# A change to a kernel

A Trainium2 kernel in raw Bass. Each change is traced through the code before it is run; then its result is given, and at the end why.

## The inputs

From the reference program:

~~~python
D_MODEL = 2048
BATCH = 1
SEQ = 256
DEPTH = 1
BRANCH_W = D_MODEL // 2
N_BRANCHES = 3
CONV_A_WIDTH = 31
ATT_PATTERNS = ((128, 1), (512, 4), (2048, 16))
ATT_GROUPS = len(ATT_PATTERNS)
ATT_HEADS = 8
ATT_HEAD_DIM = BRANCH_W // ATT_HEADS
ATT_W = ATT_GROUPS * ATT_HEADS * ATT_HEAD_DIM
ATT_BLOCK = 128
CONV_C_WIDTH = 3
OFF_Q = 2 * BRANCH_W
OFF_K = OFF_Q + ATT_W
OFF_V = OFF_K + ATT_W
OFF_C = OFF_V + ATT_W
OFF_G = OFF_C + 3 * BRANCH_W
N_IN = OFF_G + N_BRANCHES * D_MODEL
MOE_EXPERTS = 64
MOE_TOPK = 8
MOE_GROUPS = 8
MOE_TOPK_GROUPS = 4
MOE_FFN = D_MODEL // 8
MOE_SHARED_FFN = MOE_FFN
MOE_ROUTED_SCALE = 2.5
MOE_BLOCK = 128
LN_EPS = 1e-5
NEG_INF = -1e30
kernel_name = "hybrid_gated_conformer_dilated_shortconv_moe"
_drawn_inputs = setup_inputs
def setup_inputs(seed: int = 0) -> dict:
    key = jax.random.key(seed)
    ks = jax.random.split(key, 21)
    L, D, F = DEPTH, D_MODEL, MOE_FFN
    beta = (8.0 * DEPTH) ** -0.25
    def nrm(k, shape, scale):
        return jax.random.normal(k, shape, jnp.float32) * scale
    return {
        "x": nrm(ks[0], (BATCH, SEQ, D), 1.0),
        "w_in": nrm(ks[1], (L, D, N_IN), D ** -0.5),
        "conv_a_w": nrm(ks[2], (L, CONV_A_WIDTH, BRANCH_W), CONV_A_WIDTH ** -0.5),
        "conv_a_b": nrm(ks[3], (L, BRANCH_W), 0.01),
        "ln_a_g": 1.0 + nrm(ks[4], (L, BRANCH_W), 0.01),
        "ln_a_b": nrm(ks[5], (L, BRANCH_W), 0.01),
        "conv_c_w": nrm(ks[6], (L, CONV_C_WIDTH, BRANCH_W), CONV_C_WIDTH ** -0.5),
        "w_branch": nrm(ks[7], (L, N_BRANCHES, BRANCH_W, D), BRANCH_W ** -0.5),
        "w_out": nrm(ks[8], (L, D, D), D ** -0.5 * beta),
        "ln1_g": 1.0 + nrm(ks[9], (L, D), 0.01),
        "ln1_b": nrm(ks[10], (L, D), 0.01),
        "router_w": nrm(ks[11], (L, D, MOE_EXPERTS), D ** -0.5),
        "router_bias": nrm(ks[12], (L, MOE_EXPERTS), 0.01),
        "w_gate": nrm(ks[13], (L, MOE_EXPERTS, D, F), D ** -0.5),
        "w_up": nrm(ks[14], (L, MOE_EXPERTS, D, F), D ** -0.5),
        "w_down": nrm(ks[15], (L, MOE_EXPERTS, F, D), F ** -0.5 * beta),
        "ws_gate": nrm(ks[16], (L, D, MOE_SHARED_FFN), D ** -0.5),
        "ws_up": nrm(ks[17], (L, D, MOE_SHARED_FFN), D ** -0.5),
        "ws_down": nrm(ks[18], (L, MOE_SHARED_FFN, D), MOE_SHARED_FFN ** -0.5 * beta),
        "ln2_g": 1.0 + nrm(ks[19], (L, D), 0.01),
        "ln2_b": nrm(ks[20], (L, D), 0.01),
    }
def setup_inputs(seed=0):
    import zlib
    import numpy as np
    out = dict(_drawn_inputs(seed))
    spreads = {}
    factors = {'conv_a_b': 3.419, 'ln_a_g': 4.488, 'ln_a_b': 10.77, 'ln2_g': 33.893, 'ln2_b': 33.377}
    for name, (base, spread) in spreads.items():
        noise = np.random.default_rng([zlib.crc32(name.encode()), seed]).standard_normal(out[name].shape)
        drawn = base * np.exp(spread * noise) if base else spread * noise
        out[name] = __import__('jax').numpy.asarray(drawn.astype(out[name].dtype))
    for name, factor in factors.items():
        out[name] = (out[name] * factor).astype(out[name].dtype)
    return out
~~~

## The kernel

This version passes the check below. Parts that the changes do not touch are left out, as marked.

~~~python
from contextlib import ExitStack
import concourse.bass as bass
from concourse import mybir
P = 128
F32 = mybir.dt.float32
F32R = mybir.dt.float32r
I32 = mybir.dt.int32
U32 = mybir.dt.uint32
ACT = mybir.ActivationFunctionType
ALU = mybir.AluOpType
AX_X = mybir.AxisListType.X
KB = 1024
N_GROUPS_ATT = 3
# ... lines 14 to 25 left out
RING = 6
# ... lines 27 to 29 left out
        self.ring = j % 4
        self.bank = j % 2
        self.half = j % 2
        self.raw = (j // 2) % 2
        self.raw_count = base // 4 + (length // 4) * i + j // 4 + 1
        self.bank_count = base // 2 + (length // 2) * i + j // 2
        self.first = isinstance(i, int) and base + length * i + j < 4
        self.first_bank = isinstance(i, int) and base + length * i + j < 2
def build(nc, x, w_in, conv_a_w, conv_a_b, ln_a_g, ln_a_b, conv_c_w, w_branch, w_out, ln1_g, ln1_b,
          router_w, router_bias, w_gate, w_up, w_down, ws_gate, ws_up, ws_down, ln2_g, ln2_b, out):
    DEPTH, D, N_IN = w_in.shape
    assert DEPTH == 1
    TOK = x.shape[1]
    TT = TOK // P
    KT = D // P
    C = conv_a_w.shape[2]
    CT = C // P
    TAPS_A = conv_a_w.shape[1]
    TAPS_C = conv_c_w.shape[1]
    HEADS = CT
# ... lines 50 to 57 left out
    ALPHA = float((2.0 * DEPTH) ** 0.25)
# ... lines 59 to 61 left out
    MAX_JOBS = TOK * TOPK // SLOTS
    N_PAR = TAPS_A + 3 + TAPS_C
    HALF = HEADS // 2
    assert TT == 2 and KT == 16 and CT == 8 and FT == 2
    ctx = ExitStack()
    with ctx:
        base0 = -(-nc.sbuf_base // 32) * 32
        def at(name, shape, dt, kb):
            return nc.alloc_sbuf_tensor_at(name, shape, dt, offset=base0 + int(kb * KB))
# ... lines 71 to 80 stand in the diff
        dist_mod = at("dist_mod", [P, 2, 2 * P], I32, 149)
        q_k = at("q_k", [P, 2 * N_GROUPS_ATT, HALF, TOK], F32, 128)
# ... lines 83 to 90 stand in the diff
        att_p = [at(f"att_p{r}", [P, N_GROUPS_ATT * 2 * P], F32, 180 + 3 * r) for r in range(2)]
        a_pad = at("a_pad", [P, CT, TAPS_A - 1 + TOK], F32, 188)
        c_pad = at("c_pad", [P, CT, TAPS_C - 1 + TOK], F32, 188)
        gated = [at(f"gated{r}", [P, 2, TOK], F32, 188 + 2 * r) for r in range(2)]
        p_t = [at("p_t0", [P, N_GROUPS_ATT, P], F32, 203), at("p_t1", [P, 2 * N_GROUPS_ATT, P], F32, 197)]
        mask = at("mask", [P, N_GROUPS_ATT, 2, P], F32, 200)
        a_sig = [at(f"a_sig{r}", [P, TOK], F32, 203 + r) for r in range(2)]
        a_sq = at("a_sq", [P, CT, TOK], F32, 197)
        gates = at("gates", [P, CT, TOK], F32, 197)
        par = at("par", [P, CT, N_PAR], F32, 205)
# ... lines 101 to 115 left out
        merged_hi = at("merged_hi", [P, KT, TOK], F32R, 96)
        merged_lo = at("merged_lo", [P, KT, TOK], F32R, 112)
# ... lines 118 to 120 left out
        ring = [at(f"ring{r}", [P, 2, 2048], F32, 16 * r) for r in range(RING)]
# ... lines 122 to 164 left out
        before = at("before", [P, P], F32, 205.75)
        ps_proj = [nc.alloc_psum_tensor(f"ps_proj{r}", [P, 512], F32) for r in range(2)]
        ps_s = [nc.alloc_psum_tensor(f"ps_s{r}", [P, 1024], F32) for r in range(2)]
        ps_t = nc.alloc_psum_tensor("ps_t", [P, 1024], F32)
        turn_ring = [ps_s[0][:, 0:512], ps_s[0][:, 512:1024]]
        x_ring = turn_ring + [ps_t[:, 0:512], ps_t[:, 512:1024]]
        turned_p = [ps_s[0][:, 512:1024], ps_t[:, 0:768]]
        attended = [ps_t[:, 768:768 + P], ps_t[:, 768 + P:768 + 2 * P]]
        y_bank = [ps_s[c // 2][:, c % 2 * 512:(c % 2 + 1) * 512] for c in range(4)]
        y_half = [ps_s[0], ps_s[1]]
        swing = [ps_t[:, 0:512], ps_t[:, 512:1024]]
        shared_bank = [ps_proj[0][:, :], ps_proj[1][:, :], swing[0], swing[1]]
# ... lines 177 to 188 left out
        sh_up_v = ws_up.rearrange("e (p t) f -> e p (t f)", p=P)
        sh_down_v = ws_down.rearrange("e (t p) c -> e p t c", p=P)
        s_x = [sem(f"s_x{tt}") for tt in range(TT)]
        s_par, s_const, s_residue, s_turned, s_xhi, s_xlo = map(sem, (
            "s_par", "s_const", "s_residue", "s_turned", "s_xhi", "s_xlo"))
        s_raw = [sem(f"s_raw{r}") for r in range(2)]
        s_hi, s_lo, s_mm = map(sem, ("s_hi", "s_lo", "s_mm"))
        s_ev = [sem(f"s_ev{r}") for r in range(2)]
        s_scored, s_masked, s_exp, s_norm, s_pturn, s_pt, s_av, s_att = map(sem, (
# ... lines 198 to 203 stand in the diff
            "s_xr", "s_lnp", "s_var", "s_std", "s_scaled"))
        s_hturn, s_tokact, s_tokdve, s_hhi, s_hlo, s_rw, s_logit, s_score, s_chosen, s_count, s_counted, s_tab, s_bias = map(
            sem, ("s_hturn", "s_tokact", "s_tokdve", "s_hhi", "s_hlo", "s_rw", "s_logit", "s_score", "s_chosen", "s_count",
                  "s_counted", "s_tab", "s_bias"))
        s_tokturn, s_shgu, s_shsig, s_shhid, s_shturn, s_shht, s_shd, s_shacc = map(sem, (
            "s_tokturn", "s_shgu", "s_shsig", "s_shhid", "s_shturn", "s_shht", "s_shd", "s_shacc"))
        s_w = [sem(f"s_w{r}") for r in range(RING)]
        s_jobw = [sem(f"s_jobw{r}") for r in range(RING)]
        s_unit, s_select, s_gathered, s_xt, s_wmm, s_slotw, s_gu, s_sig, s_hidden, s_hturned, s_ht = map(sem, (
            "s_unit", "s_select", "s_gathered", "s_xt", "s_wmm", "s_slotw", "s_gu", "s_sig", "s_hidden", "s_hturned", "s_ht"))
        s_spread, s_spreadt, s_down, s_yhi, s_ylo, s_comb, s_acc = map(sem, (
            "s_spread", "s_spreadt", "s_down", "s_yhi", "s_ylo", "s_comb", "s_acc"))
        s_ln2p, s_done, s_turned_par, s_par_t, s_jobs, s_jobsel = map(sem, (
            "s_ln2p", "s_done", "s_turned_par", "s_par_t", "s_jobs", "s_jobsel"))
        s_stats, s_centered = map(sem, ("s_stats", "s_centered"))
        s_out = [sem(f"s_out{tt}") for tt in range(TT)]
        s_shifted = [sem(f"s_shifted{tt}") for tt in range(TT)]
        s_pool, s_dve = map(sem, ("s_pool", "s_dve"))
        def seg(name, n, length, base):
            return {"name": name, "n": n, "len": length, "base": base, "unroll": name in ("aval", "cc")}
        segs, units = [], 0
        for name, n, length in (("qk0", 6, 4), ("v0", 3, 4), ("aval", CT // 4, 4), ("agate", CT // 4, 4),
                                ("qk1", 6, 4), ("v1", 3, 4), ("cc", CT // 4, 4), ("ch", CT // 4, 4),
                                ("cb", CT // 4, 4), ("gb", 6, 12), ("out", KT // 4, 4)):
# ... lines 228 to 231 left out
        def chunk(name, i, c):
            if name in ("qk0", "v0", "qk1", "v1"):
                first = {"qk": 0, "v0": 6, "v1": 6}[name if name in ("v0", "v1") else "qk"]
                col = OFF_Q + first * C + i * C + int(name[-1]) * (C // 2) + c * 256
            elif name == "aval":
                col = i * 512 + c * 256
            elif name == "agate":
                col = C + i * 512 + c * 256
            elif name in ("cb", "cc", "ch"):
                col = OFF_C + ("cb", "cc", "ch").index(name) * C + i * 512 + c * 256
            elif name == "gb" and c < 4:
                col = OFF_G + i * (D // 2) + c * 256
            elif name == "gb":
                return w_branch_v[:, bass.ds((i // 2) * CT, CT), bass.ds((i % 2) * (D // 2) + (c - 4) * 512, 512)]
            else:
                return w_out_v[:, :, bass.ds(i * 512 + c * 256, 256)]
            return w_in_v[:, :, bass.ds(col, 256)]
        def wide(name, j):
            return name == "gb" and j >= 8
        def raw_half(u, w):
            if w:
                return raw[u.raw][:, :].rearrange("p (t c) -> p t c", t=CT)[:, :, u.half * 256:u.half * 256 + 256]
            return raw[u.raw][:, :].rearrange("p (t c) -> p t c", t=KT)[:, :, u.half * P:u.half * P + P]
        def tiles(ring, u, w):
            return ring[:, u.ring, :].rearrange("p (t c) -> p t c", t=CT if w else KT)
        def by_pair(name):
# ... lines 258 to 265 stand in the diff
                def body(i, s=s, prev=prev):
                    for j in range(s["len"]):
                        u = Unit(s["base"], s["len"], i, j)
                        per_unit(s["name"], i, j, u)
                        if j >= 3:
                            evacuate(s["name"], i, j - 3, Unit(s["base"], s["len"], i, j - 3))
                        elif not (isinstance(i, int) and i == 0):
                            jj = s["len"] + j - 3
                            evacuate(s["name"], i - 1, jj, Unit(s["base"], s["len"], i - 1, jj))
                        elif prev is not None:
# ... lines 276 to 305 left out
        def evacuated(eng, name):
            for r in range(2):
                eng.wait_ge(s_ev[r], at_seg[name]["base"] // 2)
# ... lines 309 to 326 left out
        def _(sp):
            for tt in range(TT):
                sp.dma_start(x_rows[:, tt, :], x2[tt * P:(tt + 1) * P, :]).then_inc(s_x[tt], 16)
            for s in segs:
                def body(i, s=s):
                    for c in range(s["len"] // 2):
# ... lines 333 to 335 left out
                        if s["name"] == "gb" and c >= 4:
                            dst = raw[u.raw][:, :].rearrange("p (t c) -> p t c", t=CT)
                        else:
                            dst = raw[u.raw][:, :].rearrange("p (t c) -> p t c", t=KT)
                        sp.dma_start(dst, chunk(s["name"], i, c)).then_inc(s_raw[u.raw], 16)
# ... lines 341 to 347 left out
            sp.wait_ge(s_mm, units)
            sp.dma_start(ring[2][:, :, :], sh_down_v[0]).then_inc(s_w[2], 16)
# ... lines 350 to 375 left out
            for half in range(2):
                cols = slice(half * (D // 2), (half + 1) * (D // 2))
                sp.wait_ge(s_out[1], half + 1)
                sp.dma_start(out2[P:2 * P, cols], acc[:, 1, cols]).then_inc(s_done, 16)
            sp.wait_ge(s_done, 16 * 3)
        @block.gpsimd
        def _(pool):
            pool.memset(ident[:, :], 0.0).then_inc(s_pool, 1)
            pool.memset(ones[:, :], 1.0).then_inc(s_const, 1)
            pool.wait_ge(s_pool, pool_done(1))
            pool.affine_select(out=ident[:, :], in_=ident[:, :], compare_op=ALU.not_equal, fill=1.0, base=0,
                               pattern=[[-1, P]], channel_multiplier=1).then_inc(s_const, 1)
            pool.iota(dist[:, :], pattern=[[-1, 2 * P]], base=P, channel_multiplier=1).then_inc(s_const, 1)
            pool.memset(a_pad[:, :, 0:TAPS_A - 1], 0.0).then_inc(s_const, 1)
# ... lines 390 to 396 left out
            pool.affine_select(out=m, in_=m, compare_op=ALU.is_ge, fill=MASKED, base=0,
                               pattern=[[1, 2 * P]], channel_multiplier=-1).then_inc(s_const, 1)
            for j in range(CT):
                pool.wait_ge(s_asig, j + 1)
                row = a_pad[:, j, TAPS_A - 1:]
                pool.tensor_tensor(row, row, a_sig[j % 2][:, :], ALU.mult).then_inc(s_glu, 1)
            pool.wait_ge(s_conv, CT * TAPS_A)
            pool.memset(c_pad[:, :, 0:TAPS_C - 1], 0.0).then_inc(s_const, 1)
            pool.wait_ge(s_att, 4 * HALF)
            pool.memset(merged[:, :, :], 0.0).then_inc(s_pool, 1)
            pool.wait_ge(s_pool, pool_done(1))
            def add_branch(i, k):
                w = 4 * i + k
                pool.wait_ge(s_gated, w + 1)
                if not (isinstance(w, int) and w == 0):
                    pool.wait_ge(s_added, w)
                m = merged[:, bass.ds((i % 2) * CT + 2 * k, 2), :]
                pool.tensor_tensor(m, m, gated[k % 2][:, :, :], ALU.add).then_inc(s_added, 1)
# ... lines 415 to 419 left out
            pool.wait_ge(s_mm, BASE_OUT)
# ... lines 421 to 436 left out
            pool.tensor_tensor(acc[:, 0, :], acc[:, 0, :], ln2_gt[:, :], ALU.mult).then_inc(s_centered, 1)
            pool.wait_ge(s_centered, 2)
            pool.tensor_tensor(acc[:, 0, :], acc[:, 0, :], ln2_bt[:, :], ALU.add).then_inc(s_out[0], 1)
        @block.scalar
        def _(act):
            row = 0
            for v, k in ((conv_a_w[0], TAPS_A), (conv_a_b, 1), (ln_a_g, 1), (ln_a_b, 1), (conv_c_w[0], TAPS_C)):
                act.dma_start(par_rows[row:row + k, :], v).then_inc(s_par, 16)
                row += k
            for n in range(8):
                act.wait_ge(s_turned, n + 1)
                tt, t = n // 4, n % 4 * 4
                nc.scalar.activation(x_hi[:, t:t + 4, tt * P:(tt + 1) * P],
                                     x_ring[n % 4].rearrange("p (t c) -> p t c", t=4), ACT.Copy).then_inc(s_xhi, 1)
            def split(name, i, j, u):
                if u.half == 0:
                    act.wait_ge(s_raw[u.raw], 16 * u.raw_count)
                if not u.first:
                    act.wait_ge(s_mm, u.n - 3)
# ... lines 456 to 498 stand in the diff
                    w = N_GROUPS_ATT * P * (r + 1)
                    act.wait_ge(s_masked, n + 1)
                    nc.scalar.activation(att_p[r][:, 0:w], att_p[r][:, 0:w], ACT.Exp, bias=neg_max[r],
                                         accum_out=row_sum[r]).then_inc(s_exp, 1)
            def take_probs(half, head):
                for r in range(2):
                    n = 2 * (HALF * half + head) + r
                    act.wait_ge(s_pturn, n + 1)
                    if HALF * half + head:
                        act.wait_ge(s_av, HALF * half + head)
                    nc.scalar.activation(p_t[r][:, :, :],
                                         turned_p[r][:, 0:3 * (r + 1) * P].rearrange("p (a b) -> p a b", b=P),
                                         ACT.Copy).then_inc(s_pt, 1)
            def take_values(half, head):
                act.wait_ge(s_av, HALF * half + head + 1)
                for r in range(2):
                    nc.scalar.activation(branch[:, 1, HALF * half + head, r * P:(r + 1) * P], attended[r],
                                         ACT.Copy).then_inc(s_att, 1)
            def attend(half, w):
                if 7 <= w < 7 + HALF:
                    take_values(half, w - 7)
                if 6 <= w < 6 + HALF:
                    take_probs(half, w - 6)
                if 5 <= w < 5 + HALF:
                    exps(half, w - 5)
            def after(name, i, j):
                first = isinstance(i, int) and i == 0
                last = j == 3
                if name in ("aval", "cc"):
# ... lines 528 to 530 left out
                if first and last and name == "ch":
                    act.wait_ge(s_acent, 1)
                    nc.scalar.activation(a_sq[:, :, :], branch[:, 0, :, :], ACT.Square).then_inc(s_asq, 1)
                if first and last and name == "cb":
# ... lines 535 to 537 left out
                    for c in range(CT):
                        nc.scalar.activation(branch[:, 0, c, :], branch[:, 0, c, :], ACT.Silu,
                                             scale=par[:, c, TAPS_A + 1:TAPS_A + 2],
                                             bias=par[:, c, TAPS_A + 2:TAPS_A + 3]).then_inc(s_aout, 1)
                if name == "gb" and j == 6:
                    if first:
                        act.wait_ge(s_aout, CT)
                        evacuated(act, "gb")
                    nc.scalar.activation(branch_hi[:, :, :],
                                         branch[:, bass.ds(i // 2, 1), :, :].rearrange("p n t c -> p (n t) c"),
                                         ACT.Copy).then_inc(s_brhi, 1)
                if name == "out" and first and j in (0, 2):
                    act.wait_ge(s_added, 20 if j == 0 else 24)
                    for c in range(j, j + 2):
                        nc.scalar.activation(merged_hi[:, 4 * c:4 * c + 4, :], merged[:, 4 * c:4 * c + 4, :],
                                             ACT.Copy).then_inc(s_mhi, 1)
# ... lines 554 to 557 left out
            for tt in range(TT):
                act.wait_ge(s_shifted[tt], 1)
                nc.scalar.activation(h_turn[:, tt, :].rearrange("p (t q) -> p t q", t=KT),
                                     acc[:, tt, :].rearrange("p (q t) -> p t q", t=KT), ACT.Copy).then_inc(s_hturn, 1)
            for n in range(0, 8, 2):
                act.wait_ge(s_tokturn, n + 1)
                tt, t = n // 4, n % 4 * 4
                nc.scalar.activation(xt[:, t:t + 4, tt * P:(tt + 1) * P],
                                     tok_bank[n % 6].rearrange("p (t c) -> p t c", t=4), ACT.Copy).then_inc(s_tokact, 1)
            for tt in range(TT):
                act.wait_ge(s_hturn, tt + 1)
                nc.scalar.activation(h_hi[:, tt, :], h_turn[:, tt, :], ACT.Copy).then_inc(s_hhi, 1)
            act.wait_ge(s_logit, 1)
            nc.scalar.activation(scores[:, :, :], swing[0][:, 0:TT * E].rearrange("p (a e) -> p a e", a=TT),
                                 ACT.Sigmoid).then_inc(s_score, 1)
            def take_gathered(q, first):
                for t in range(first, first + 4):
                    act.wait_ge(s_gathered, 8 * q + t + 1)
                    nc.scalar.activation(xt[:, 2 * t:2 * t + 2, :].rearrange("p a c -> p (a c)"), swing[gather_swing(t)],
                                         ACT.Copy).then_inc(s_xt, 1)
            def silu(p, k):
# ... lines 579 to 581 left out
                nc.scalar.activation(gate_sig[:, :], ps_proj[k][:, 0:F], ACT.Silu).then_inc(s_sig, 1)
            def take_hidden(p):
                act.wait_ge(s_hturned, p + 1)
                nc.scalar.activation(ht[:, :, :], swing[0][:, 0:F].rearrange("p (f c) -> p f c", f=FT),
                                     ACT.Copy).then_inc(s_ht, 1)
            def take_spread(n):
                act.wait_ge(s_spread, n + 1)
                nc.scalar.activation(spread_t[:, :, :], swing[1].rearrange("p (k c) -> p k c", k=2),
                                     ACT.Copy).then_inc(s_spreadt, 1)
            def take_rows(p, k):
                act.wait_ge(s_down, p + 1)
                for half in range(2):
                    nc.scalar.activation(y_hi[k][:, half * 1024:(half + 1) * 1024], y_half[half][:, :],
                                         ACT.Copy).then_inc(s_yhi, 1)
            for tt in range(TT):
                act.wait_ge(s_shgu, 1)
                nc.scalar.activation(sh_hidden[tt][:, :], ps_proj[tt][:, 0:F], ACT.Silu).then_inc(s_shsig, 1)
            take_gathered(0, 0)
            act.wait_ge(s_shturn, 1)
            nc.scalar.activation(sh_ht[:, :, :], swing[0].rearrange("p (f c) -> p f c", f=FT), ACT.Copy).then_inc(s_shht, 1)
# ... lines 602 to 615 left out
            def one_job(i):
                for t in range(4):
                    act.wait_ge(s_gathered, 8 * QUADS + 4 * i + t + 1)
                    nc.scalar.activation(xt[:, 4 * t:4 * t + 4, 0:2 * SLOTS], swing[t % 2].rearrange("p (a c) -> p a c", a=4),
                                         ACT.Copy).then_inc(s_xt, 1)
                act.wait_ge(s_spread, QUADS + i + 1)
                nc.scalar.activation(spread_t[:, 0, :], swing[1][:, 0:TOK], ACT.Copy).then_inc(s_spreadt, 1)
# ... lines 623 to 630 left out
        def _(dve):
            dve.wait_ge(s_const, 4)
# ... lines 633 to 637 left out
            for g in (1, 2):
                nc.vector.tensor_scalar(mask[:, g, :, :].rearrange("p a b -> p (a b)"), dist_mod[:, g - 1, :], 1.0,
                                        MASKED, ALU.min, ALU.mult).then_inc(s_residue, 1)
            for n in range(8):
                dve.wait_ge(s_xhi, n + 1)
                tt, t = n // 4, n % 4 * 4
                nc.vector.tensor_tensor(x_lo[:, t:t + 4, tt * P:(tt + 1) * P],
                                        x_ring[n % 4].rearrange("p (t c) -> p t c", t=4),
                                        x_hi[:, t:t + 4, tt * P:(tt + 1) * P].bitcast(F32),
                                        ALU.subtract).then_inc(s_xlo, 1)
            def split(name, i, j, u):
                dve.wait_ge(s_hi, u.n + 1)
                w = wide(name, j)
# ... lines 651 to 669 stand in the diff
                        if k == 0:
                            ins = nc.vector.tensor_scalar(y, v, w, None, ALU.mult)
                        else:
                            ins = nc.vector.scalar_tensor_tensor(out=y, in0=v, scalar=w, in1=y, op0=ALU.mult, op1=ALU.add)
# ... lines 674 to 706 stand in the diff
                    if n == 0:
                        dve.wait_ge(s_const, 5)
                    dve.wait_ge(s_scored, n + 1)
                    if n >= 2:
                        dve.wait_ge(s_pturn, n - 1)
                    p = att_p[r][:, 0:3 * kt * P].rearrange("p (g k) -> p g k", g=N_GROUPS_ATT)
                    m = mask[:, :, 2 - kt:2, :].rearrange("p g a b -> p g (a b)")
                    nc.vector.tensor_tensor_reduce(p, ps_s[r][:, 0:3 * kt * P].rearrange("p (g k) -> p g k", g=N_GROUPS_ATT),
                                                   m, SCALE, NEG, ALU.add, ALU.max, row_max[r]).then_inc(s_dve, 1)
                    dve.wait_ge(s_dve, dve_done(1))
                    nc.vector.tensor_scalar(neg_max[r], row_max[r], -1.0, None, ALU.mult).then_inc(s_masked, 1)
                for r in range(2):
                    n, kt = 2 * (HALF * half + head) + r, r + 1
# ... lines 720 to 722 left out
                    nc.vector.tensor_scalar(att_p[r][:, 0:3 * kt * P], att_p[r][:, 0:3 * kt * P], row_rcp[r], None,
                                            ALU.mult).then_inc(s_norm, 1)
            def conv_tap(tap, const):
                if const and tap == 0:
                    dve.wait_ge(s_glu, CT)
                    dve.wait_ge(s_par_t, 2)
                else:
                    dve.wait_ge(s_conv, CT * tap)
                for c in range(CT):
                    v = a_pad[:, c, bass.ds(tap, TOK)]
                    w = par[:, c, bass.ds(tap, 1)]
                    y = branch[:, 0, c, :]
# ... lines 735 to 739 left out
            def after(name, i, j):
# ... lines 741 to 757 left out
                if first and j == 3 and name == "ch":
                    dve.wait_ge(s_asum, 1)
                    nc.vector.tensor_scalar(a_mean[:, :], ps_s[0][:, 0:TOK], 1.0 / C, None, ALU.mult).then_inc(s_dve, 1)
# ... lines 761 to 764 left out
                if first and j == 3 and name == "cb":
                    dve.wait_ge(s_asum, 2)
                    nc.vector.tensor_scalar(a_mean[:, :], ps_s[0][:, 512:512 + TOK], 1.0 / C, LN_EPS, ALU.mult,
                                            ALU.add).then_inc(s_avar, 1)
# ... lines 769 to 771 left out
                    nc.vector.tensor_tensor(branch[:, 0, :, :], branch[:, 0, :, :],
                                            a_mean[:, :].unsqueeze(1).to_broadcast([P, CT, TOK]),
                                            ALU.mult).then_inc(s_anorm, 1)
                if name == "gb" and j == 6:
                    dve.wait_ge(s_brhi, i + 1)
                    nc.vector.tensor_tensor(branch_lo[:, :, :],
                                            branch[:, bass.ds(i // 2, 1), :, :].rearrange("p n t c -> p (n t) c"),
                                            branch_hi[:, :, :].bitcast(F32), ALU.subtract).then_inc(s_brlo, 1)
# ... lines 780 to 797 left out
            nc.vector.tensor_scalar(var_eps, mean_var[:, :, 1], LN_EPS, None, ALU.add).then_inc(s_var, 1)
# ... lines 799 to 801 left out
            for tt in range(TT):
                step(nc.vector.scalar_tensor_tensor(out=acc[:, tt, :], in0=acc[:, tt, :], scalar=mean_var[:, tt, 0:1],
                                                    in1=ln_g[:, :], op0=ALU.subtract, op1=ALU.mult))
                nc.vector.scalar_tensor_tensor(out=acc[:, tt, :], in0=acc[:, tt, :], scalar=rstd[:, tt:tt + 1],
                                               in1=ln_b[:, :], op0=ALU.mult, op1=ALU.add).then_inc(s_shifted[tt], 1)
# ... lines 807 to 873 left out
            def select_quad(q, turned):
# ... lines 875 to 881 left out
                nc.vector.tensor_copy(quad_w[:, :, :], weight[:, :, bass.ds(4 * q, 4)]).then_inc(s_select, 1)
# ... lines 883 to 889 left out
            def product(p, k):
# ... lines 891 to 893 left out
                nc.vector.scalar_tensor_tensor(out=hidden[:, :], in0=ps_proj[k][:, F:2 * F], scalar=slot_w[:, k:k + 1],
                                               in1=gate_sig[:, :], op0=ALU.mult, op1=ALU.mult).then_inc(s_hidden, 1)
            def take_rows(p, k):
                for half in range(2):
                    dve.wait_ge(s_yhi, 2 * p + half + 1)
                    cols = slice(half * 1024, (half + 1) * 1024)
                    nc.vector.tensor_tensor(y_lo[k][:, cols], y_half[half][:, :], y_hi[k][:, cols].bitcast(F32),
                                            ALU.subtract).then_inc(s_ylo, 1)
            def add_up(n, tt):
                for c in range(4):
                    u = n + 4 * tt + c
                    dve.wait_ge(s_comb, u + 1)
                    cols = acc[:, tt, c * 512:(c + 1) * 512]
                    nc.vector.tensor_tensor(cols, swing[(c + tt) % 2], cols, ALU.add).then_inc(s_acc, 1)
            weights_of_tokens()
            select_quad(0, False)
            for tt in range(TT):
                dve.wait_ge(s_shsig, tt + 1)
                nc.vector.tensor_tensor(sh_hidden[tt][:, :], ps_proj[tt][:, F:2 * F], sh_hidden[tt][:, :],
                                        ALU.mult).then_inc(s_shhid, 1)
# ... lines 914 to 918 left out
            for c in range(4):
                cols = acc[:, 1, c * 512:(c + 1) * 512]
                nc.vector.scalar_tensor_tensor(out=cols, in0=cols, scalar=ALPHA, in1=shared_bank[c],
                                               op0=ALU.mult, op1=ALU.add).then_inc(s_shacc, 1)
            dve.wait_ge(s_shd, 2)
            for half in range(2):
                cols = acc[:, 0, half * 1024:(half + 1) * 1024]
                nc.vector.scalar_tensor_tensor(out=cols, in0=cols, scalar=ALPHA, in1=y_half[half][:, :],
                                               op0=ALU.mult, op1=ALU.add).then_inc(s_shacc, 1)
# ... lines 928 to 947 left out
            def one_job(i):
                dve.wait_ge(s_spread, QUADS + i)
                for a in range(2):
                    e = dve.value_load(job_expert[0:1, bass.ds(2 * i + a, 1)], min_val=0, max_val=E - 1)
                    first = dve.value_load(job_first[0:1, bass.ds(2 * i + a, 1)], min_val=0, max_val=TOK)
                    for tt in range(TT):
                        nc.vector.tensor_scalar(select[:, tt, a * SLOTS:(a + 1) * SLOTS],
                                                iota_slot[:, bass.ds(first, SLOTS)],
                                                slot_of[:, tt, bass.ds(e, 1)], None, ALU.is_equal).then_inc(s_jobsel, 1)
                    nc.vector.tensor_copy(quad_w[:, :, a:a + 1], weight[:, :, bass.ds(e, 1)]).then_inc(s_jobsel, 1)
# ... lines 958 to 968 left out
            for tt in range(TT):
# ... lines 970 to 972 left out
                nc.vector.tensor_scalar(var_eps[:, tt:tt + 1], mean_var[:, tt, 1:2], LN_EPS, None,
                                        ALU.add).then_inc(s_var, 1)
# ... lines 975 to 982 left out
            for half in range(2):
                cols = slice(half * (D // 2), (half + 1) * (D // 2))
                step(nc.vector.tensor_tensor(acc[:, 1, cols], acc[:, 1, cols], ln2_gt[:, cols], ALU.mult))
                nc.vector.tensor_tensor(acc[:, 1, cols], acc[:, 1, cols], ln2_bt[:, cols], ALU.add).then_inc(s_out[1], 1)
        @block.tensor
        def _(pe):
            pe.wait_ge(s_const, 2)
# ... lines 990 to 1000 left out
            def multiply(name, i, j, u):
                if by_pair(name) and j % 2 == 0:
                    return
                pe.wait_ge(s_lo, u.n + 1)
                if by_pair(name):
                    for r in range(2):
                        pe.wait_ge(s_ev[r], u.bank_count - 1)
                elif not u.first_bank:
# ... lines 1009 to 1045 stand in the diff
                    n = 2 * (HALF * half + head) + kt - 1
                    if n >= 2:
                        pe.wait_ge(s_masked, n - 1)
                    for g in range(N_GROUPS_ATT):
                        ins = pe.matmul(ps_s[kt - 1][:, g * kt * P:(g + 1) * kt * P],
                                        q_t[:, g, head, (kt - 1) * P:kt * P], k_t[:, g, head, 0:kt * P],
                                        start=True, stop=True)
                    ins.then_inc(s_scored, 1)
            def turn_probs(half, head):
                for kt in (1, 2):
                    n = 2 * (HALF * half + head) + kt - 1
                    pe.wait_ge(s_norm, n + 1)
                    if n >= 2:
                        pe.wait_ge(s_pt, n - 1)
                        pe.wait_ge(s_att, 2 * (HALF * half + head))
# ... lines 1061 to 1064 left out
            def values(half, head):
                pe.wait_ge(s_pt, 2 * (HALF * half + head) + 2)
                for kt in (1, 2):
                    for m in range(3 * kt):
                        ins = pe.matmul(attended[kt - 1], v_rows[:, m // kt, head, m % kt, :], p_t[kt - 1][:, m, :],
                                        start=(m == 0), stop=(m == 3 * kt - 1))
                ins.then_inc(s_av, 1)
            def channel_sum(src, col):
                for c in range(CT):
                    ins = pe.matmul(ps_s[0][:, col:col + TOK], ones[:, :], src[:, c, :], start=(c == 0), stop=(c == CT - 1))
# ... lines 1075 to 1082 left out
            def before_unit(name, w):
# ... lines 1084 to 1093 left out
                if name == "ch" and w == 0:
                    pe.wait_ge(s_conv, CT * TAPS_A)
# ... lines 1096 to 1151 left out
            pe.sem_inc(s_shgu, 1)
# ... lines 1153 to 1194 left out
            pe.sem_inc(s_unit, 1)
            def gate_up(p, j, k, landed, count):
# ... lines 1197 to 1205 left out
                if j == 3:
                    pe.wait_ge(s_unit, N_SHARED + 6 * p + 4)
                    pe.sem_inc(s_gu, 1)
# ... lines 1209 to 1216 left out
            def down(p, j, landed, count):
# ... lines 1218 to 1232 left out
                if j == 5:
                    pe.wait_ge(s_unit, N_SHARED + 6 * p + 6)
                    pe.sem_inc(s_down, 1)
# ... lines 1236 to 1363 left out
~~~

## The check

Each version is built for the chip and then run in the instruction-level simulator with its race detector on. The run must end, and the outputs must be finite and agree with the reference within bounds. A version can fail by a data race, a semaphore race, a deadlock, NaN or inf, wrong values, a read of memory that it has not written, or a refusal by the build. The simulator fills memory that was never written with NaN and refuses most reads of bytes that still belong to an earlier tile.

## Change 1, to the kernel above

~~~diff
--- before.py
+++ after.py
@@ -71,10 +71,10 @@
         def sem(name):
             return ctx.enter_context(nc.semaphore(name))
         raw = [at(f"raw{r}", [P, 4096], F32, 16 * r) for r in range(2)]
-        w_hi = at("w_hi", [P, 4, 2048], F32R, 32)
-        w_lo = at("w_lo", [P, 4, 2048], F32R, 64)
-        x_hi = at("x_hi", [P, KT, TOK], F32R, 96)
-        x_lo = at("x_lo", [P, KT, TOK], F32R, 112)
+        w_both = at("w_both", [P, 2, 4, 2048], F32R, 32)
+        w_hi, w_lo = w_both[:, 0, :, :], w_both[:, 1, :, :]
+        x_both = at("x_both", [P, 2, KT, TOK], F32R, 96)
+        x_hi, x_lo = x_both[:, 0, :, :], x_both[:, 1, :, :]
         x_rows = at("x_rows", [P, TT, D], F32, 128)
         par_rows = at("par_rows", [N_PAR, C], F32, 144)
         dist = at("dist", [P, 2 * P], I32, 148)
@@ -83,8 +83,8 @@
         q_t, k_t = q_k[:, 0:N_GROUPS_ATT, :, :], q_k[:, N_GROUPS_ATT:, :, :]
         v_rows = at("v_rows", [P, N_GROUPS_ATT, HALF, TT, P], F32, 152)
         merged = at("merged", [P, KT, TOK], F32, 128)
-        branch_hi = at("branch_hi", [P, CT, TOK], F32R, 144)
-        branch_lo = at("branch_lo", [P, CT, TOK], F32R, 152)
+        branch_both = at("branch_both", [P, 2, CT, TOK], F32R, 144)
+        branch_hi, branch_lo = branch_both[:, 0, :, :], branch_both[:, 1, :, :]
         a_mean = at("a_mean", [P, TOK], F32, 160)
         a_rstd = at("a_rstd", [P, TOK], F32, 161)
         branch = at("branch", [P, 3, CT, TOK], F32, 164)
@@ -198,6 +198,8 @@
             "s_scored", "s_masked", "s_exp", "s_norm", "s_pturn", "s_pt", "s_av", "s_att"))
         s_asig, s_glu, s_conv, s_asum, s_acent, s_asq, s_avar, s_astd, s_anorm, s_aout = map(sem, (
             "s_asig", "s_glu", "s_conv", "s_asum", "s_acent", "s_asq", "s_avar", "s_astd", "s_anorm", "s_aout"))
+        s_main, s_wmain, s_summed, s_gsig, s_chsum, s_cbsum, s_wsum, s_osum = map(sem, (
+            "s_main", "s_wmain", "s_summed", "s_gsig", "s_chsum", "s_cbsum", "s_wsum", "s_osum"))
         s_ctap, s_gated, s_added, s_brhi, s_brlo, s_mhi, s_mlo = map(sem, (
             "s_ctap", "s_gated", "s_added", "s_brhi", "s_brlo", "s_mhi", "s_mlo"))
         s_xr, s_lnp, s_var, s_std, s_scaled = map(sem, (
@@ -258,8 +260,13 @@
             return name in ("v0", "v1", "out")
         def pair_out(j):
             if j // 2 == 0:
-                return ps_s[0][:, 512 * (j % 2):512 * (j % 2) + 2 * P]
-            return ps_proj[j % 2][:, 0:2 * P]
+                return ps_s[0][:, 512 * (j % 2):512 * (j % 2) + 512]
+            return ps_proj[j % 2][:, :]
+        MAINS_BEFORE = {"qk0": 0, "v0": 24, "aval": 36, "qk1": 44, "v1": 68, "cc": 80}
+        def mains(name, i, j):
+            return MAINS_BEFORE[name] + 4 * i + j + 1
+        def wide_out(u):
+            return [ps_s[1], ps_t][u.bank][:, :].rearrange("p (h a c) -> p h a c", h=2, a=2)
         def stream(eng, per_unit, evacuate, after, before_last):
             prev = None
             for s in segs:
@@ -456,43 +463,41 @@
                 w = wide(name, j)
                 nc.scalar.activation(tiles(w_hi, u, w), raw_half(u, w), ACT.Copy).then_inc(s_hi, 1)
             def evacuate(name, i, j, u):
-                if name in ("ch", "cb", "out") or wide(name, j):
-                    return
-                act.wait_ge(s_mm, u.n + 1)
-                ps = ps_proj[u.bank][:, 0:TOK]
+                main = ps_proj[u.bank][:, 0:TOK]
                 if name in ("qk0", "qk1"):
                     both = q_k[:, bass.ds(i, 1), j, :]
-                    ins = nc.scalar.activation(both.rearrange("p a c -> p (a c)"), ps, ACT.Copy)
+                    act.wait_ge(s_mm, u.n + 1)
+                    nc.scalar.activation(both.rearrange("p a c -> p (a c)"), main, ACT.Copy).then_inc(s_main, 1)
                 elif name in ("v0", "v1"):
                     m = j // 2 * 2
                     dst = v_rows[:, bass.ds(i, 1), m:m + 2, j % 2, :].rearrange("p a h c -> p (a h) c")
-                    ins = nc.scalar.activation(dst, pair_out(j).rearrange("p (h c) -> p h c", h=2), ACT.Copy)
+                    act.wait_ge(s_mm, u.n + 1)
+                    nc.scalar.activation(dst, pair_out(j)[:, 0:2 * P].rearrange("p (h c) -> p h c", h=2),
+                                         ACT.Copy).then_inc(s_main, 1)
                 elif name == "aval":
                     dst = a_pad[:, bass.ds(4 * i + j, 1), TAPS_A - 1:].rearrange("p a c -> p (a c)")
                     if j == 0 and isinstance(i, int):
                         act.wait_ge(s_const, 4)
-                    ins = nc.scalar.activation(dst, ps, ACT.Copy)
+                    act.wait_ge(s_mm, u.n + 1)
+                    nc.scalar.activation(dst, main, ACT.Copy).then_inc(s_main, 1)
                 elif name == "agate":
-                    n = 4 * i + j
-                    if not (isinstance(n, int) and n < 2):
-                        act.wait_ge(s_glu, n - 1)
-                    ins = nc.scalar.activation(a_sig[j % 2][:, :], ps, ACT.Sigmoid)
-                    ins.then_inc(s_asig, 1)
-                    act.wait_ge(s_asig, n + 1)
-                    act.sem_inc(s_ev[u.bank], 1)
-                    return
+                    act.wait_ge(s_summed, 4 * i + j + 1)
+                    nc.scalar.activation(a_sig[j % 2][:, :], a_sig[j % 2][:, :], ACT.Sigmoid).then_inc(s_asig, 1)
                 elif name == "cc":
                     if j == 0 and isinstance(i, int):
                         act.wait_ge(s_const, 6)
                     dst = c_pad[:, bass.ds(4 * i + j, 1), TAPS_C - 1:].rearrange("p a c -> p (a c)")
-                    ins = nc.scalar.activation(dst, ps, ACT.Copy)
-                else:
-                    if j == 0 and not (isinstance(i, int) and i == 0):
-                        act.wait_ge(s_gated, 4 * i)
-                    elif j == 0:
-                        act.wait_ge(s_aout, CT)
-                    ins = nc.scalar.activation(gates[:, j, :], ps, ACT.Sigmoid)
-                ins.then_inc(s_ev[u.bank], 1)
+                    act.wait_ge(s_mm, u.n + 1)
+                    nc.scalar.activation(dst, main, ACT.Copy).then_inc(s_main, 1)
+                elif name == "gb" and j < 8:
+                    act.wait_ge(s_summed, CT * (i + 1) + j + 1)
+                    nc.scalar.activation(gates[:, j, :], gates[:, j, :], ACT.Sigmoid).then_inc(s_gsig, 1)
+                elif name == "gb":
+                    w = 4 * i + j - 8
+                    if not (isinstance(w, int) and w < 2):
+                        act.wait_ge(s_added, w - 1)
+                    act.wait_ge(s_mm, u.n + 1)
+                    nc.scalar.activation(gated[j % 2][:, :, :], wide_out(u)[:, :, 0, :], ACT.Copy).then_inc(s_wmain, 1)
             def exps(half, head):
                 for r in range(2):
                     n = 2 * (HALF * half + head) + r
@@ -651,19 +656,46 @@
                 nc.vector.tensor_tensor(tiles(w_lo, u, w), raw_half(u, w), tiles(w_hi, u, w).bitcast(F32),
                                         ALU.subtract).then_inc(s_lo, 1)
             def evacuate(name, i, j, u):
-                if not (name in ("ch", "cb", "out") or wide(name, j)):
-                    return
                 dve.wait_ge(s_mm, u.n + 1)
-                if name == "ch":
+                ps = ps_proj[u.bank]
+                rest = ps[:, TOK:2 * TOK]
+                both_sums = ps[:, :].rearrange("p (a c) -> p c a", a=2)
+                if name in ("qk0", "qk1"):
+                    both = q_k[:, bass.ds(i, 1), j, :].rearrange("p a c -> p (a c)")
+                    dve.wait_ge(s_main, mains(name, i, j))
+                    nc.vector.tensor_tensor(both, rest, both, ALU.add).then_inc(s_ev[u.bank], 1)
+                elif name in ("v0", "v1"):
+                    m = j // 2 * 2
+                    dst = v_rows[:, bass.ds(i, 1), m:m + 2, j % 2, :].rearrange("p a h c -> p (a h) c")
+                    dve.wait_ge(s_main, mains(name, i, j))
+                    nc.vector.tensor_tensor(dst, pair_out(j)[:, 2 * P:4 * P].rearrange("p (h c) -> p h c", h=2), dst,
+                                            ALU.add).then_inc(s_ev[u.bank], 1)
+                elif name == "aval":
+                    dst = a_pad[:, bass.ds(4 * i + j, 1), TAPS_A - 1:].rearrange("p a c -> p (a c)")
+                    dve.wait_ge(s_main, mains(name, i, j))
+                    nc.vector.tensor_tensor(dst, rest, dst, ALU.add).then_inc(s_ev[u.bank], 1)
+                elif name == "agate":
+                    n = 4 * i + j
+                    if not (isinstance(n, int) and n < 2):
+                        dve.wait_ge(s_glu, n - 1)
+                    nc.vector.tensor_reduce(a_sig[j % 2][:, :], both_sums, AX_X, ALU.add).then_inc(s_summed, 1)
+                    dve.wait_ge(s_summed, n + 1)
+                    dve.sem_inc(s_ev[u.bank], 1)
+                elif name == "cc":
+                    dst = c_pad[:, bass.ds(4 * i + j, 1), TAPS_C - 1:].rearrange("p a c -> p (a c)")
+                    dve.wait_ge(s_main, mains(name, i, j))
+                    nc.vector.tensor_tensor(dst, rest, dst, ALU.add).then_inc(s_ev[u.bank], 1)
+                elif name == "ch":
                     n = 4 * i + j
                     if j == 0 and isinstance(i, int):
                         evacuated(dve, "ch")
-                        dve.wait_ge(s_const, 6)
                         dve.wait_ge(s_pturn, 4 * HALF)
+                    y = branch[:, 2, bass.ds(n, 1), :].rearrange("p a c -> p (a c)")
+                    nc.vector.tensor_reduce(y, both_sums, AX_X, ALU.add).then_inc(s_ev[u.bank], 1)
+                    dve.wait_ge(s_ev[u.bank], u.bank_count + 1)
                     dst = c_pad[:, bass.ds(n, 1), TAPS_C - 1:].rearrange("p a c -> p (a c)")
-                    nc.vector.tensor_tensor(dst, ps_proj[u.bank][:, 0:TOK], dst, ALU.mult).then_inc(s_ev[u.bank], 1)
-                    dve.wait_ge(s_ev[u.bank], u.bank_count + 1)
-                    y = branch[:, 2, bass.ds(n, 1), :].rearrange("p a c -> p (a c)")
+                    nc.vector.tensor_tensor(dst, y, dst, ALU.mult).then_inc(s_chsum, 1)
+                    dve.wait_ge(s_chsum, n + 1)
                     for k in range(TAPS_C):
                         v = c_pad[:, bass.ds(n, 1), k:k + TOK].rearrange("p a c -> p (a c)")
                         w = par[:, bass.ds(n, 1), TAPS_A + 3 + k:TAPS_A + 4 + k].rearrange("p a c -> p (a c)")
@@ -674,33 +706,50 @@
                         ins.then_inc(s_ctap, 1)
                         dve.wait_ge(s_ctap, n * TAPS_C + k + 1)
                 elif name == "cb":
-                    y = branch[:, 2, bass.ds(4 * i + j, 1), :].rearrange("p a c -> p (a c)")
-                    nc.vector.tensor_tensor(y, ps_proj[u.bank][:, 0:TOK], y, ALU.mult).then_inc(s_ev[u.bank], 1)
+                    n = 4 * i + j
+                    if j == 0 and isinstance(i, int):
+                        dve.wait_ge(s_att, 4 * HALF)
+                    elif not (isinstance(n, int) and n < 2):
+                        dve.wait_ge(s_cbsum, n - 1)
+                    y = branch[:, 2, bass.ds(n, 1), :].rearrange("p a c -> p (a c)")
+                    nc.vector.tensor_reduce(a_sig[j % 2][:, :], both_sums, AX_X, ALU.add).then_inc(s_ev[u.bank], 1)
+                    dve.wait_ge(s_ev[u.bank], u.bank_count + 1)
+                    nc.vector.tensor_tensor(y, a_sig[j % 2][:, :], y, ALU.mult).then_inc(s_cbsum, 1)
                 elif name == "out":
                     if j == 0 and isinstance(i, int):
                         dve.wait_ge(s_xr, 16)
                     cols = acc[:, j % 2, bass.ds(512 * i + 2 * P * (j // 2), 2 * P)]
-                    nc.vector.scalar_tensor_tensor(out=cols, in0=cols, scalar=ALPHA, in1=pair_out(j),
-                                                   op0=ALU.mult, op1=ALU.add).then_inc(s_ev[u.bank], 1)
+                    sums = pair_out(j)
+                    nc.vector.scalar_tensor_tensor(out=cols, in0=cols, scalar=ALPHA, in1=sums[:, 0:2 * P],
+                                                   op0=ALU.mult, op1=ALU.add).then_inc(s_osum, 1)
+                    dve.wait_ge(s_osum, 4 * i + j + 1)
+                    nc.vector.tensor_tensor(cols, sums[:, 2 * P:4 * P], cols, ALU.add).then_inc(s_ev[u.bank], 1)
                     if j == 3:
                         for r in range(2):
                             dve.wait_ge(s_ev[r], u.bank_count + 1)
                         for tt in range(TT):
                             nc.vector.bn_stats(stats[:, tt, bass.ds(i, 1), :].rearrange("p a b -> p (a b)"),
                                                acc[:, tt, bass.ds(512 * i, 512)]).then_inc(s_stats, 1)
+                elif not wide(name, j):
+                    if j == 0 and not (isinstance(i, int) and i == 0):
+                        dve.wait_ge(s_gated, 4 * i)
+                    elif j == 0:
+                        dve.wait_ge(s_aout, CT)
+                    n = CT * (i + 1) + j
+                    nc.vector.tensor_reduce(gates[:, j, :], both_sums, AX_X, ALU.add).then_inc(s_summed, 1)
+                    dve.wait_ge(s_summed, n + 1)
+                    dve.sem_inc(s_ev[u.bank], 1)
                 else:
                     k = j - 8
                     w = 4 * i + k
-                    if not (isinstance(w, int) and w < 2):
-                        dve.wait_ge(s_added, w - 1)
+                    g = gated[k % 2][:, :, :]
+                    dve.wait_ge(s_wmain, w + 1)
+                    nc.vector.tensor_tensor(g, wide_out(u)[:, :, 1, :], g, ALU.add).then_inc(s_wsum, 1)
+                    dve.wait_ge(s_wsum, w + 1)
+                    dve.sem_inc(s_ev[u.bank], 1)
                     if k == 0:
-                        dve.wait_ge(s_ev[0], u.bank_count)
-                        dve.wait_ge(s_ev[1], u.bank_count)
-                    nc.vector.tensor_tensor(gated[k % 2][:, :, :].rearrange("p a c -> p (a c)"), ps_proj[u.bank][:, :],
-                                            gates[:, 2 * k:2 * k + 2, :].rearrange("p a c -> p (a c)"),
-                                            ALU.mult).then_inc(s_gated, 1)
-                    dve.wait_ge(s_gated, w + 1)
-                    dve.sem_inc(s_ev[u.bank], 1)
+                        dve.wait_ge(s_gsig, CT * (i + 1))
+                    nc.vector.tensor_tensor(g, g, gates[:, 2 * k:2 * k + 2, :], ALU.mult).then_inc(s_gated, 1)
             def softmax(half, head):
                 for r in range(2):
                     n, kt = 2 * (HALF * half + head) + r, r + 1
@@ -1009,37 +1058,35 @@
                     pe.wait_ge(s_ev[u.bank], u.bank_count)
                 w = wide(name, j)
                 hi, lo = tiles(w_hi, u, w), tiles(w_lo, u, w)
-                ps = ps_proj[u.bank]
                 if w:
                     if j == 8:
                         pe.wait_ge(s_brlo, i + 1)
                     for half in range(2):
-                        n = 0
+                        sums = wide_out(u)[:, half, :, :]
+                        cols = slice(half * P, (half + 1) * P)
                         for t in range(CT):
-                            for a, b in ((hi, branch_hi), (hi, branch_lo), (lo, branch_hi)):
-                                ins = pe.matmul(ps[:, half * TOK:(half + 1) * TOK], a[:, t, half * P:(half + 1) * P],
-                                                b[:, t, :], start=(n == 0), stop=(n == 3 * CT - 1))
-                                n += 1
+                            pe.matmul(sums, hi[:, t, cols], branch_both[:, :, t, :], start=(t == 0), stop=False)
+                            ins = pe.matmul(sums[:, 0, :], lo[:, t, cols], branch_hi[:, t, :], start=False,
+                                            stop=(t == CT - 1))
                 elif by_pair(name):
-                    hi, lo = (a[:, u.ring - 1:u.ring + 1, :].rearrange("p r (t c) -> p r t c", t=KT) for a in (w_hi, w_lo))
+                    hi = w_hi[:, u.ring - 1:u.ring + 1, :].rearrange("p r (t c) -> p r t c", t=KT)
+                    both = w_both[:, :, u.ring - 1:u.ring + 1, :].rearrange("p a r (t c) -> p a r t c", t=KT)
                     m_hi, m_lo = (merged_hi, merged_lo) if name == "out" else (x_hi, x_lo)
                     if name == "out" and j == 1 and isinstance(i, int):
                         pe.wait_ge(s_mlo, 4)
                     for tt in range(TT):
-                        n = 0
+                        sums = pair_out(j - 1 + tt)
                         for t in range(KT):
-                            for a, b in ((m_hi, hi), (m_hi, lo), (m_lo, hi)):
-                                ins = pe.matmul(pair_out(j - 1 + tt), a[:, t, tt * P:(tt + 1) * P], b[:, :, t, :],
-                                                start=(n == 0), stop=(n == 3 * KT - 1))
-                                n += 1
+                            pe.matmul(sums, m_hi[:, t, tt * P:(tt + 1) * P], both[:, :, :, t, :], start=(t == 0), stop=False)
+                            ins = pe.matmul(sums[:, 0:2 * P], m_lo[:, t, tt * P:(tt + 1) * P], hi[:, :, t, :], start=False,
+                                            stop=(t == KT - 1))
                     ins.then_inc(s_mm, 2)
                     return
                 else:
-                    n = 0
+                    sums = ps_proj[u.bank]
                     for t in range(KT):
-                        for a, b in ((hi, x_hi), (hi, x_lo), (lo, x_hi)):
-                            ins = pe.matmul(ps[:, 0:TOK], a[:, t, :], b[:, t, :], start=(n == 0), stop=(n == 3 * KT - 1))
-                            n += 1
+                        pe.matmul(sums[:, :], hi[:, t, :], x_both[:, :, t, :], start=(t == 0), stop=False)
+                        ins = pe.matmul(sums[:, 0:TOK], lo[:, t, :], x_hi[:, t, :], start=False, stop=(t == KT - 1))
                 ins.then_inc(s_mm, 1)
             def scores_of(half, head):
                 for kt in (1, 2):
~~~

### Trace

1. The hunks in order:
 - Allocation: `w_both` [P,2,4,2048], `x_both` [P,2,KT,TOK], `branch_both` [P,2,CT,TOK] replace hi/lo pairs; the old names become slices.
 - Eight semaphores: `s_main, s_wmain, s_summed, s_gsig, s_chsum, s_cbsum, s_wsum, s_osum`.
 - `pair_out` widens to 512 columns; `mains` and `wide_out` (`ps_s[1]`, `ps_t`) are new.
 - ScalarE `evacuate`: copies the main half, or applies Sigmoid in place.
 - VectorE `evacuate`: adds the other half and makes every `s_ev` increment; `a_sig` and `gates` are now first written here.
 - TensorE `multiply`: two matmuls per k-tile, the first 512 columns wide.

2. Bytes. `w_both` is 2·4·2048·4 = 64 KB at 32 to 96; `x_both` 32 KB at 96 to 128; `branch_both` 16 KB at 144 to 160. Each slice lands on its old address. No byte moves.

3. Algebra of `multiply`. The first matmul gives hi·[hi, lo] over 512 columns and the second adds lo·hi onto columns 0:256. Main plus rest is hi·hi + lo·hi + hi·lo, the former three products. For pairs, `both[:, :, :, t, :]` is [P,2,2,128], 512 columns with three free dims; `sums[:, 0:2 * P]` matches the hi half. Correct.

4. Does the partial second matmul upset the written bits? `start=(t == 0)` falls only on the 512-wide matmul, which covers its whole bank. The Trainium skill's PSUM page says a start clears the bank's bits and later matmuls add where the bit is set. At t=0 the second matmul finds its bits set and adds. `wide_out` half 0 and half 1 are separate 2 KiB banks, so the second half's start does not clear the first. The rest columns never see `stop=True`; that page says the stop flag has no observable effect on hardware.

5. `mains` counts: qk0 6·4 = 24, v0 12 gives 36, aval 8 gives 44, agate adds none, qk1 24 gives 68, v1 12 gives 80. First qk0 waits 1; v0 at i=2, j=3 waits 36; cc's last waits 88. They agree with one `s_main` increment per such unit.

6. Two readers of one bank: VectorE waits `s_main` or `s_wmain` before reading, so ScalarE has finished. `s_ev` follows the VectorE read. Pair reuse: v0, i=1, j=1 waits `bank_count - 1`, which equals the count after the j=0 and j=1 evacuations of i=0. At i=0, j=3 the wait is base/2, all earlier `ps_proj` users. Covered.

7. agate. VectorE writes `a_sig`, ScalarE waits `s_summed` 4i+j+1, writes in place, and the pool multiplies after `s_asig`. At n=2 VectorE waits `s_glu` 1, glu 0, which frees slot 0. Is a_pad complete for the pool? The aval add increments `s_ev`, TensorE waits on that within two units, and agate's `s_mm` follows. Yes.

8. `a_sig` at 203 to 205 overlaps `p_t0` (203 to 204.5), and VectorE has no `s_av` wait for n<2. Formerly ScalarE's own waits covered this. VectorE waits `s_mm` of agate unit 0. Matmuls complete in program order, so any `values(0, ...)` queued before that unit has finished reading. The placement lines are left out; printed `attend` runs under the unrolled aval, which is consistent with attention ending there.

9. cb. `a_sig` also overlaps `a_sq[:, 6:8, :]` (203 to 205), written by ScalarE at the end of ch's first trip and read by `channel_sum`. VectorE's first cb reduce precedes its `dve.wait_ge(s_asum, 2)`. Again `s_mm` orders it if the second sum is queued before cb unit 0; that line is left out, so no race is shown. `dve.wait_ge(s_att, 4 * HALF)` waits 16 = 8 heads · 2, disposing of `p_t0`. For n=2 `s_cbsum` ≥ 1 covers unit 0's read of the slot; n=7 waits 6, covering unit 5.

10. `s_ev` in cb now fires at the reduce, before the multiply into `branch[:, 2]`. Does branch 2 get read early? It is read at gb i=4, j=6. VectorE is strict FIFO and ScalarE has meanwhile waited on many later VectorE increments, such as `s_summed`. Unit 7's multiply is long past.

11. ch: `s_const` 6 was removed, but ScalarE's cc waits for it and VectorE follows through `s_main`. `y` overlaps att_p; `s_pturn` 16 still precedes the first write. The reduce, the product and each tap are separated by waits on `s_ev`, `s_chsum` and `s_ctap`.

12. gb gates. `s_summed` starts at 8 after agate; at i=0, j=0 ScalarE waits 9, at i=5, j=7 waits 56. VectorE's n+1 matches. `s_gsig` waits 8(i+1) before the products. Rewriting gates at the next i waits `s_gated` 4i. First write waits `s_aout`.

13. gb wide. ScalarE writes gated, over old c_pad; it passed `evacuated(act, "gb")` at j=6, after the taps. At w=2 it waits `s_added` 1, the pool's add of w=0. VectorE waits `s_wmain` w+1, adds, waits `s_wsum`, releases the bank, then multiplies. TensorE's first use of `ps_t` comes after cb's `s_ev`, which follows `s_att` 16, so `attended` has been read.

14. out: the first fused add increments `s_osum`, waited at 4i+j+1, then the rest is added and `s_ev` fires before `bn_stats`. Every VectorE instruction has at most one PSUM input. `both_sums` reduces an inner dim of 2 to [P,256].

15. Could the engines wait in a cycle? At trip j VectorE needs `s_hi` j, issued before ScalarE's evacuation of j-3. ScalarE's agate wait needs VectorE's evacuation of the same unit, which needs only `s_mm` and earlier glu. At out j=2 ScalarE evacuates gb unit 11 before the `s_added` 24 wait, going by the printed order. In aval, evacuation moves from ScalarE to VectorE; printed `exps` placement at w-5 held ScalarE to the same condition. VectorE's softmax placement is left out.

16. No printed line yields a failure. The riskiest new access is VectorE's `a_sig` write over `p_t0` and `a_sq`, closed by `dve.wait_ge(s_mm, u.n + 1)` with TensorE's in-order completion, subject to unprinted placement. The forecast is a pass, with a data race there or a deadlock in attention as the remaining doubt.

Verdict before the run: it passes the check (chance of passing: 75 in 100).

### Result

The version passed the check. It also gave the right result on a Trainium2 chip.

## Why change 1 passed

A near version read memory that it had not written, or went out of bounds:

~~~text
RuntimeError: Attempt to read data for sbuf tensor x_both_56 (id: 13) accessed memory that's potentially conflicting with
  - x_hi_53 (line 70, 
~~~

From that version to this one:

~~~diff
--- before.py
+++ after.py
@@ -72,10 +72,8 @@
             return ctx.enter_context(nc.semaphore(name))
         raw = [at(f"raw{r}", [P, 4096], F32, 16 * r) for r in range(2)]
-        w_hi = at("w_hi", [P, 4, 2048], F32R, 32)
-        w_lo = at("w_lo", [P, 4, 2048], F32R, 64)
-        x_hi = at("x_hi", [P, KT, TOK], F32R, 96)
-        x_lo = at("x_lo", [P, KT, TOK], F32R, 112)
         w_both = at("w_both", [P, 2, 4, 2048], F32R, 32)
+        w_hi, w_lo = w_both[:, 0, :, :], w_both[:, 1, :, :]
         x_both = at("x_both", [P, 2, KT, TOK], F32R, 96)
+        x_hi, x_lo = x_both[:, 0, :, :], x_both[:, 1, :, :]
         x_rows = at("x_rows", [P, TT, D], F32, 128)
         par_rows = at("par_rows", [N_PAR, C], F32, 144)
@@ -86,7 +84,6 @@
         v_rows = at("v_rows", [P, N_GROUPS_ATT, HALF, TT, P], F32, 152)
         merged = at("merged", [P, KT, TOK], F32, 128)
-        branch_hi = at("branch_hi", [P, CT, TOK], F32R, 144)
-        branch_lo = at("branch_lo", [P, CT, TOK], F32R, 152)
         branch_both = at("branch_both", [P, 2, CT, TOK], F32R, 144)
+        branch_hi, branch_lo = branch_both[:, 0, :, :], branch_both[:, 1, :, :]
         a_mean = at("a_mean", [P, TOK], F32, 160)
         a_rstd = at("a_rstd", [P, TOK], F32, 161)
~~~

The easiest place to break is the first matmul that reads hi and lo as one operand: `pe.matmul(sums[:, :], hi[:, t, :], x_both[:, :, t, :], ...)`. ScalarE writes those bytes as `x_hi` and VectorE as `x_lo`. The line `x_hi, x_lo = x_both[:, 0, :, :], x_both[:, 1, :, :]` makes both names views of the tensor that the matmul reads, so writer and reader use one handle.

The near version allocated `x_hi` at 96, `x_lo` at 112 and `x_both` at 96 as separate tensors. Its addresses were the same and its data would have been in place. The message names exactly that pair: a read of `x_both` whose memory conflicts with `x_hi`.

The deciding rule is read from the message together with the check's refusal of bytes that still belong to an earlier tile: bytes written under one tensor's name are refused to most reads under another. `w_both` and `branch_both` had the same fault and received the same cure, though the run stopped before reaching them, so their failure is not run. Other overlaps, such as `a_sig` over `p_t0`, are written under the new name before being read.

The sums also hold: `start=(t == 0)` sits on the matmul that covers the whole bank, so the narrower one adds onto bits already set.

The trace in hindsight. The forecast was right. Steps 1 and 2 touch the real risk: "the old names become slices" and "Each slice lands on its old address". Neither says that sharing a handle, not an address, is what lets the joint read pass; the near version had the same addresses and failed.

One clause of step 15 is inexact by the diff: "In aval, evacuation moves from ScalarE to VectorE". ScalarE still copies the main half under `s_main`; only the rest and the `s_ev` release move to VectorE, as step 1 has it. The recounted numbers hold: `mains` 24, 36, 44, 68, 80, 88; `s_summed` 9 to 56; `s_gsig` 48 in all; the byte ranges.

Steps 8, 9 and 15 rest on left-out lines. In step 8 "printed `attend` runs under the unrolled aval" has no printed call, and `attend` takes w up to 10 while the eight aval units give 4i+j only up to 7. The pass settles these races and deadlocks for the simulator; the chip run gave right values.

To carry over. When two on-chip buffers are joined so that one instruction reads both, check that the old names are views of the new tensor and not separate allocations at the same offsets, since this checker refuses most reads of bytes written under another tensor's name.
